# A change to a kernel

A Trainium2 kernel in raw Bass. Each change is traced through the code before it is run; then its result is given, and at the end why.

## The inputs

From the reference program:

~~~python
D_MODEL = 1024
BATCH = 1
SEQ = 512
DEPTH = 1
DEC_BATCH = 1
DEC_SEQ = 64
PAST_LEN = 256
CHUNK = 64
D_MIX = D_MODEL
D_CONV = 3 * D_MIX // 8
CONV_WIDTH = 3
D_POOL = D_MIX // 4
POOL_WINDOWS = (2, 4, 8, 16)
N_POOL_GROUPS = 4
POOL_GROUP = D_POOL // N_POOL_GROUPS
POOL_HIST = max(POOL_WINDOWS) - 1
D_SGU = D_MIX - D_CONV - D_POOL
SGU_HEADS = 4
SGU_HEAD_DIM = D_SGU // SGU_HEADS
SGU_LEN = 128
D_PROJ = 3 * D_CONV + D_POOL + 2 * D_SGU
SPLIT_POINTS = (D_CONV, 2 * D_CONV, 3 * D_CONV, 3 * D_CONV + D_POOL, 3 * D_CONV + D_POOL + D_SGU)
N_GROUPS = 4
EXPERTS_PER_GROUP = 8
N_EXPERTS = N_GROUPS * EXPERTS_PER_GROUP
TOP_K_FINE = 2
D_EXPERT = D_MODEL // 2
EPS = 1e-6
kernel_name = 'hybrid_conv_pool_sgu_hiermoe_stream_step'
_drawn_inputs = setup_inputs
def setup_inputs(seed: int = 0) -> dict:
    key = jax.random.key(seed)
    ks = jax.random.split(key, 24)
    f32 = jnp.float32
    nrm = lambda k, shape, s: (jax.random.normal(k, shape, f32) * s)
    return {
        'x_prompt': nrm(ks[0], (BATCH, SEQ, D_MODEL), 1.0),
        'x_sample': nrm(ks[1], (DEC_BATCH, DEC_SEQ, D_MODEL), 1.0),
        'state_conv': nrm(ks[2], (DEPTH, DEC_BATCH, CONV_WIDTH - 1, D_CONV), 1.0),
        'state_pool': nrm(ks[3], (DEPTH, DEC_BATCH, POOL_HIST, D_POOL), 1.0),
        'norm1_g': 1.0 + nrm(ks[4], (DEPTH, D_MODEL), 0.02),
        'w_in': nrm(ks[5], (DEPTH, D_MODEL, D_PROJ), D_MODEL ** -0.5),
        'conv_w': nrm(ks[6], (DEPTH, CONV_WIDTH, D_CONV), CONV_WIDTH ** -0.5),
        'pool_w': nrm(ks[7], (DEPTH, N_POOL_GROUPS, POOL_GROUP, POOL_GROUP), POOL_GROUP ** -0.5),
        'pool_scale': 1.0 + nrm(ks[8], (DEPTH, D_POOL), 0.02),
        'sgu_w': nrm(ks[9], (DEPTH, SGU_HEADS, SGU_LEN, SGU_LEN), SGU_LEN ** -0.5),
        'sgu_b': 1.0 + nrm(ks[10], (DEPTH, SGU_HEADS, SGU_LEN), 0.02),
        'w_out': nrm(ks[11], (DEPTH, D_MIX, D_MODEL), D_MIX ** -0.5),
        'norm2_g': 1.0 + nrm(ks[12], (DEPTH, D_MODEL), 0.02),
        'router_coarse_w': nrm(ks[13], (DEPTH, D_MODEL, N_GROUPS), D_MODEL ** -0.5),
        'router_coarse_b': nrm(ks[14], (DEPTH, N_GROUPS), 0.01),
        'router_fine_w': nrm(ks[15], (DEPTH, D_MODEL, N_EXPERTS), D_MODEL ** -0.5),
        'router_fine_b': nrm(ks[16], (DEPTH, N_EXPERTS), 0.01),
        'moe_w_gate': nrm(ks[17], (DEPTH, N_EXPERTS, D_MODEL, D_EXPERT), D_MODEL ** -0.5),
        'moe_w_up': nrm(ks[18], (DEPTH, N_EXPERTS, D_MODEL, D_EXPERT), D_MODEL ** -0.5),
        'moe_w_down': nrm(ks[19], (DEPTH, N_EXPERTS, D_EXPERT, D_MODEL), D_EXPERT ** -0.5),
        'final_norm_g': 1.0 + nrm(ks[20], (D_MODEL,), 0.02),
    }
def setup_inputs(seed=0):
    import zlib
    import numpy as np
    out = dict(_drawn_inputs(seed))
    spreads = {}
    factors = {'pool_scale': 15.471,
     'sgu_b': 11.641,
     'router_coarse_b': 11.887,
     'router_fine_b': 14.236,
     'final_norm_g': 25.744,
     'norm2_g': 5.523,
     'state_conv': 4.623}
    for name, (base, spread) in spreads.items():
        noise = np.random.default_rng([zlib.crc32(name.encode()), seed]).standard_normal(out[name].shape)
        drawn = base * np.exp(spread * noise) if base else spread * noise
        out[name] = __import__('jax').numpy.asarray(drawn.astype(out[name].dtype))
    for name, factor in factors.items():
        out[name] = (out[name] * factor).astype(out[name].dtype)
    return out
~~~

## The kernel

This version passes the check below. Parts that the changes do not touch are left out, as marked.

~~~python
import concourse.bass as bass
from concourse import mybir
from concourse.alu_op_type import AluOpType as ALU
F32 = mybir.dt.float32
BF16 = mybir.dt.bfloat16
F32R = mybir.dt.float32r
I32 = mybir.dt.int32
ACT = mybir.ActivationFunctionType
AX = mybir.AxisListType
P = 128
D = 1024
KD = D // P
# ... lines 13 to 23 left out
NG, EPG, NE = 4, 8, 32
# ... lines 25 to 40 left out
NSLOT = 3
# ... lines 42 to 79 left out
def build(nc, x_prompt, x_sample, state_conv, state_pool, norm1_g, w_in, conv_w, pool_w, pool_scale,
# ... lines 81 to 195 left out
    nblk = post("nblk", [P, 3, NE])
    t_o = post("t_o", [P, NOV, NE])
    at_k = post("at_k", [P, 5, NT * 2])
    t_k = post("t_k", [P, NT * 2, MAX_J])
    back = region(routing_at, where["zp"])
    y_hi = [back(f"y_hi{b}", [P, D // 2], F32R) for b in range(2)]
    y_lo = [back(f"y_lo{b}", [P, D // 2], F32R) for b in range(2)]
    home = [back(f"home{b}", [P, T], F32R) for b in range(2)]
    p1 = region(where["zp"], pool_end)
    cbuf = p1("cbuf", [P, 3, T])
    junk = nc.alloc_sbuf_tensor_at("junk", [P, D], F32, offset=where["win_a"])
    junk_last = nc.alloc_sbuf_tensor_at("junk_last", [P, D], F32, offset=where["mixT"])
    yconv = p1("yconv", [P, 3, YC])
    p2 = region(where["zp"], pool_end)
    hn2p = p2("hn2p", [P, 2, D])
    hn2T = [p2("hn2T_0", [P, KD, P]),
            nc.alloc_sbuf_tensor_at("hn2T_1", [P, KD, P], F32, offset=hn2T_at)]
    tri_b = p2("tri_b", [P, P], BF16)
    ones_b = p2("ones_b", [P, P], BF16)
    EARLY = 3
    RAW = 2
    t_g = p2("t_g", [P, NT, NG])
    Mb = p2("Mb", [P, NT + 1, NE], BF16)
    oh_g = p2("oh_g", [P, EARLY, NG])
    t_ge = p2("t_ge", [P, EARLY, NG, EPG])
    sel = p2("sel", [P, EARLY, EPG])
    t_e = p2("t_e", [P, EARLY, EPG])
    oh_k = p2("oh_k", [P, EARLY, 2, EPG])
    oh_both = p2("oh_both", [P, EARLY, EPG])
    p3 = region(where["zp"], pool_end)
    xg = p3("xg", [P, NSLOT, D // 2])
    onehot_s = p3("onehot_s", [P, NT * 2, 2, BLK], F32R)
    onehot_c = p3("onehot_c", [P, NT * 2, NOV])
    onehot_p = p3("onehot_p", [P, NT * 2, 3, NOV], F32R)
    third = region(where["onehot_s"], pool_end)
    y_hi.append(third("y_hi2", [P, D // 2], F32R))
    y_lo.append(third("y_lo2", [P, D // 2], F32R))
    home.append(third("home2", [P, T], F32R))
    xT_past = nc.alloc_sbuf_tensor_at("xT_past", [P, KD // 2, P], F32, offset=where["xg"])
    scaled_x = w1[SPARE][:, 0, 0:2, :].rearrange("p k f -> p (k f)")
    choices = memb[:].rearrange("p t k e -> p (t k) e")
    ps = nc.alloc_psum_tensor("ps", [P, 8, 512], F32)
    def con(name):
        a, b = CONSTS[name]
        return cst[:, a:b]
    ident = con("ident")
    sem = nc.alloc_semaphore
    consts_in, params_in, sguw_in, sgub_in = sem("consts_in"), sem("params_in"), sem("sguw_in"), sem("sgub_in")
    x_in = [sem(f"x_in{j}") for j in range(NT)]
    wi_in = {g: sem(f"wi_in_{g}") for g in "puchb"}
    wi_in_v = [sem(f"wi_in_v{i}") for i in range(4)]
    V_ROWS = [slice(i * KD // 4, (i + 1) * KD // 4) for i in range(4)]
    v_hi, v_lo, wi_hi_ready, wi_lo_ready = sem("v_hi"), sem("v_lo"), sem("wi_hi_ready"), sem("wi_lo_ready")
    hT_hi_ready, hT_lo_ready = sem("hT_hi_ready"), sem("hT_lo_ready")
    wo_hi_ready, wo_lo_ready, mix_hi_ready, mix_lo_ready = (sem("wo_hi_ready"), sem("wo_lo_ready"),
                                                            sem("mix_hi_ready"), sem("mix_lo_ready"))
    g1_in = sem("g1_in")
    poolw_in, router_in, wo_in, gf_in = (sem("poolw_in"), sem("router_in"),
                                                sem("wo_in"), sem("gf_in"))
    zeroed, tri_ready, rw_ready = sem("zeroed"), sem("tri_ready"), sem("rw_ready")
    g2p_in, pick_ready, picked, rows_taken = sem("g2p_in"), sem("pick_ready"), sem("picked"), sem("rows_taken")
    prm_ps, prm_ready, wm_ps, wm_ready = sem("prm_ps"), sem("prm_ready"), sem("wm_ps"), sem("wm_ready")
    hist_ready = sem("hist_ready")
    warm, std1, h_ready, hT_ps = sem("warm"), sem("std1"), sem("h_ready"), sem("hT_ps")
    v_ps, v_ready = sem("v_ps"), sem("v_ready")
    proj_ps, evac_act, evac_dve = sem("proj_ps"), sem("evac_act"), sem("evac_dve")
    sgu_ps, sgu_read, sgu_ready = sem("sgu_ps"), sem("sgu_read"), sem("sgu_ready")
    pooled_ready, pool_ps, pool_ready = sem("pooled_ready"), sem("pool_ps"), sem("pool_ready")
    st_ready, st_ps, st_rows, st_out = sem("st_ready"), sem("st_ps"), sem("st_rows"), sem("st_out")
    wo_ps, x2_ready, std2, hn2_ready = sem("wo_ps"), sem("x2_ready"), sem("std2"), sem("hn2_ready")
    hn2_out = [sem("hn2_out0"), sem("hn2_out1"), sem("hn2_out_last")]
    inv2 = sem("inv2")
    hn2T_ps, hn2T_ready, L_ps, L_ready = sem("hn2T_ps"), sem("hn2T_ready"), sem("L_ps"), sem("L_ready")
    gdiff_ready, gexp_ready, kdiff_ready, kexp_ready = (sem("gdiff_ready"), sem("gexp_ready"),
                                                        sem("kdiff_ready"), sem("kexp_ready"))
    memb_ready, pos_ps, onehot_ready, idx_ps, idx_ready, nov_ready = (
        sem("memb_ready"), sem("pos_ps"), sem("onehot_ready"), sem("idx_ps"), sem("idx_ready"),
        sem("nov_ready"))
    xg_zero, rows_in = sem("xg_zero"), sem("rows_in")
    w1_in = [[sem(f"w1_in{s}_{half}") for half in range(2)] for s in range(NSLOT)]
# ... lines 276 to 282 stand in the diff
                                                    sem("routed"))
    def block_sems(tag):
        return {name: sem(name + tag) for name in ("xT_ps", "xT_ready", "half_ps", "gu_ps", "silu_ready", "h_exp",
                                                   "hexT_ps", "hexT_ready", "dn_ps", "hi_ready", "lo_ready",
                                                   "home_ps", "added")}
    main, spill = block_sems(""), block_sems("_past")
    std3, rstd_ready, scaled, y_done = sem("std3"), sem("rstd_ready"), sem("scaled"), sem("y_done")
    out_ready = [sem(f"out_ready{j}") for j in range(NT)]
    dve_step, act_step = sem("dve_step"), sem("act_step")
    CHUNKS = [("p", 0), ("p", 1)] + [(g, q) for g in "uchb" for q in range(3)]
    NCH = len(CHUNKS)
    MIX_ORDER = (6, 7, 5, 3, 4, 0, 1, 2)
    WO_PIECES = ((1, 4, 6, 5), (1, 6, 8, 5), (0, 0, 2, 8), (0, 2, 4, 8), (0, 4, 6, 8), (0, 6, 8, 11), (1, 0, 2, 11),
                 (1, 2, 4, 11))
    WO_FIRST = 6
    nth = {ch: n for n, ch in enumerate(CHUNKS)}
    ON_ACT = "puc"
    WARM_START = (3, 1)
    def evacuated(eng, n):
        mine = CHUNKS[n][0] in ON_ACT
        count = sum((g in ON_ACT) == mine for g, _ in CHUNKS[:n + 1])
        eng.wait_ge(evac_act if mine else evac_dve, count)
    def pair(n):
        return 2 * (n % 2)
    halves = ((0, 0, HT), (1, HT, T))
    segs = ((0, 0, HT, 0, 0), (1, 0, SEQ - HT, HT, 0), (1, SEQ - HT, HT, SEQ, 1))
    def blocks_past(eng, before, body, after):
        eng.wait_ge(nov_ready, 1)
        count = eng.value_load(nov[0:1, 0:1], min_val=0, max_val=NOV)
        with eng.If(count > 0):
            before()
            with eng.Fori(0, count) as b:
                body(b)
            after(count)
    hn2_last = x_sb[P - DEC:P, NT - 1, :]
    LOGITS_BANK = (6, 7, 6, 3, 6)
    def rows_landed(n):
        return 16 * (n // NSLOT + (n % NSLOT > 0))
# ... lines 321 to 326 stand in the diff
    LAST_ORDER = (0, 1, 2, 3, 4)
    LAST_BANKS = (LOW, HIGH, (0, 1), (2, 3), LOW)
    def places_in_pair(p):
        return (LAST_ORDER, LAST_BANKS) if p == NPAIR - 1 else (ORDER, BANKS)
    SUMMED = 3
    def whole_row(j):
        a, b = LAST_BANKS[j]
        return ps[0:TOK[j], a:b + 1, :].rearrange("p b c -> p (b c)")
    def added_by(p, j):
        return p * NT + places_in_pair(p)[0].index(j) + 1
    with nc.Block() as block:
        @block.sync
        def _(sp):
            x_rows = [x_prompt[0, j * P:(j + 1) * P, :] for j in range(4)] + [x_sample[0]]
            wi_v = w_in[0].rearrange("(k p) n -> p k n", p=P)
            def load_wi_v(i):
                sp.dma_start(wi["v"][:, V_ROWS[i], :], wi_v[:, V_ROWS[i], COL_V:COL_V + D_SGU]).then_inc(wi_in_v[i], 16)
            def load_wi(g, a, n):
                sp.dma_start(wi[g][:], wi_v[:, :, a:a + n]).then_inc(wi_in[g], 16)
            def load_x(j):
                sp.dma_start(x_sb[0:TOK[j], j, :], x_rows[j]).then_inc(x_in[j], 16)
            load_x(0)
            sp.dma_start(gain[:], norm1_g[0:1, :].broadcast_to([P, D])).then_inc(g1_in, 16)
            sp.dma_start(cst[:], consts[:, 0:NKEPT]).then_inc(consts_in, 16)
            load_wi_v(0)
            load_wi_v(1)
            load_x(1)
            load_wi_v(2)
            load_wi_v(3)
            for j in range(2, NT):
                load_x(j)
            sp.dma_start(sguw[:], sgu_w[0].rearrange("h i j -> i h j")).then_inc(sguw_in, 16)
            sp.dma_start(prm[R_CW:R_PS, :], conv_w[0].rearrange("k (q p) -> (k q) p", p=P)).then_inc(params_in, 16)
            sp.dma_start(prm[R_PS:R_SC, :], pool_scale[0].rearrange("(q p) -> q p", p=P)).then_inc(params_in, 16)
            sp.dma_start(prm[R_SC:R_SP, :], state_conv[0, 0].rearrange("r (q p) -> (r q) p", p=P)).then_inc(params_in, 16)
            sp.dma_start(prm[R_SP:R_G2, :], state_pool[0, 0].rearrange("r (q p) -> (r q) p", p=P)).then_inc(params_in, 16)
            sp.dma_start(prm[R_G2:R_ALL, :], norm2_g[0].rearrange("(k p) -> k p", p=P)).then_inc(params_in, 16)
            load_wi("p", COL_P, D_POOL)
            load_wi("u", COL_U, D_SGU)
            for head in range(HEADS):
                for q in range(3):
                    a, b = max(head * HEAD_DIM, q * P), min((head + 1) * HEAD_DIM, (q + 1) * P)
                    if a < b:
                        sp.dma_start(bfull[a - q * P:b - q * P, q, :],
                                     sgu_b[0, head:head + 1, :].broadcast_to([b - a, P])).then_inc(sgub_in, 16)
            sp.wait_ge(zeroed, 2)
            for g in range(4):
                r, a = g // 2, 64 * (g % 2)
                sp.dma_start(pool_wbd[a:a + 64, r, a:a + 64], pool_w[0, g]).then_inc(poolw_in, 16)
            load_wi("c", COL_C, D_CONV)
            load_wi("h", COL_H, D_CONV)
            sp.wait_ge(h_ready, NT)
            sp.dma_start(gain[:], final_g.rearrange("(o d) -> o d", o=1).broadcast_to([P, D])).then_inc(gf_in, 16)
            sp.dma_start(rw[:, :, 0:NG], rc_w[0].rearrange("(k p) e -> p k e", p=P)).then_inc(router_in, 16)
            sp.dma_start(rw[:, :, NG:NG + NE], rf_w[0].rearrange("(k p) e -> p k e", p=P)).then_inc(router_in, 16)
            sp.dma_start(g2p[:], norm2_g[0].rearrange("(p k) -> p k", p=P)).then_inc(g2p_in, 16)
            sp.dma_start(rbias[:, 0:NG], rc_b[0:1, :].broadcast_to([P, NG])).then_inc(router_in, 16)
            sp.dma_start(rbias[:, NG:NG + NE], rf_b[0:1, :].broadcast_to([P, NE])).then_inc(router_in, 16)
            sp.wait_ge(v_ps, NT)
            load_wi("b", COL_B, D_CONV)
            sp.wait_ge(v_ready, NT)
            sp.dma_start(new_sgu_v[0, 0], v_sb[0:DEC, NT - 1, :]).then_inc(st_out, 16)
            gate_v = w_gate[0].rearrange("e (p k) f -> p e (k f)", p=P)
# ... lines 390 to 396 stand in the diff
                                     (gate_v, up_v)[a][:, bass.ds(e, 1), k.start * F:k.stop * F]).then_inc(landed, 16)
            def load_first_quarters(e, s):
                for i, freed in enumerate((quarter_ps, main["half_ps"])):
                    sp.wait_ge(freed, 1)
                    k = slice(i * KD // 4, (i + 1) * KD // 4)
                    for a in range(2):
                        sp.dma_start(w1[s][:, a:a + 1, k, :].rearrange("p a k f -> p a (k f)"),
                                     (gate_v, up_v)[a][:, bass.ds(e, 1), k.start * F:k.stop * F]
                                     ).then_inc((w1_first, w1_in[s][0])[i], 16)
            def load_gate_up(e, s, parts=(0, 1), halves=(0, 1), landed=None):
                for half in halves:
                    k = slice(half * (KD // 2), (half + 1) * (KD // 2))
                    for a in parts:
                        sp.dma_start(w1[s][:, a:a + 1, k, :].rearrange("p a k f -> p a (k f)"),
                                     (gate_v, up_v)[a][:, bass.ds(e, 1), k.start * F:k.stop * F]
                                     ).then_inc((landed or w1_in[s])[half], 16)
            def load_down(e, s, landed=None, second=None):
                for half in range(2):
                    sp.dma_start(wd[s][:, 2 * half:2 * half + 2, :].rearrange("p (o c) d -> p o (c d)", o=1),
                                 down_v[:, bass.ds(e, 1), half, :]
                                 ).then_inc(second if second and half else landed or wd_in[s], 16)
            sp.wait_ge(proj_ps, nth["u", 2] + 1)
            for half in range(2):
                sp.dma_start(wo[:, half, :, :], w_out[0, :, half * (D // 2):(half + 1) * (D // 2)].rearrange(
                    "(k p) n -> p k n", p=P)).then_inc(wo_in, 16)
            sp.wait_ge(st_rows, 2)
            sp.dma_start(new_conv_prompt[0, 0], conv_rows[0:2, :]).then_inc(st_out, 16)
            sp.dma_start(new_conv_sample[0, 0], conv_rows[2:4, :]).then_inc(st_out, 16)
            sp.dma_start(new_pool_prompt[0, 0], pool_rows[0:POOL_HIST, :]).then_inc(st_out, 16)
            sp.dma_start(new_pool_sample[0, 0], pool_rows[POOL_HIST:2 * POOL_HIST, :]).then_inc(st_out, 16)
            sp.wait_ge(st_out, 80)
            sp.wait_ge(proj_ps, NCH)
            sp.wait_ge(evac_dve, 6)
            load_gate_up(0, 0)
            load_down(0, 0)
            load_gate_up(2, 2, parts=(1,), halves=(0,))
            sp.wait_ge(wo_ps, NT)
            load_gate_up(1, 1, parts=(0,))
            load_down(1, 1)
            hn2_v = hn2_rows.rearrange("(t h) d -> t (h d)", h=2)
            def store_hn2(j):
                rows = hn2_last if j == NT - 1 else hn2p[0:TOK[j], j % 2, :]
                sp.wait_ge(hn2_ready, j + 1)
                sp.dma_start(hn2_v[j * P:j * P + TOK[j], :], rows).then_inc(hn2_out[2 if j == NT - 1 else j % 2], 16)
            def load_down_half(e, s, half):
                sp.dma_start(wd[s][:, 2 * half:2 * half + 2, :].rearrange("p (o c) d -> p o (c d)", o=1),
                             down_v[:, bass.ds(e, 1), half, :]).then_inc(wd_in[s], 16)
            store_hn2(0)
            sp.wait_ge(wo_ps, NT + 2)
            load_gate_up(2, 2, parts=(1,), halves=(1,))
            store_hn2(1)
            store_hn2(2)
            sp.wait_ge(wo_ps, NT + 4)
            load_down_half(2, 2, 0)
            sp.wait_ge(wo_ps, 2 * NT)
            load_gate_up(1, 1, parts=(1,), halves=(0,))
            store_hn2(3)
            load_gate_up(1, 1, parts=(1,), halves=(1,))
            load_gate_up(2, 2, parts=(0,))
            store_hn2(4)
            sp.wait_ge(L_ps, NT)
            load_down_half(2, 2, 1)
            sp.wait_ge(picks_ready, 2)
            sp.dma_start(row_ids[:], consts[:, NKEPT:NCONST]).then_inc(rows_in, 16)
            for n in range(NSLOT, NE):
                s, done = n % NSLOT, n - NSLOT + 1
                if n == NSLOT:
                    load_first_quarters(n, s)
                else:
# ... lines 466 to 472 stand in the diff
                sp.wait_ge(main["dn_ps"], done)
                load_down(n, s, second=wd_last if n == NE - 1 else None)
            def before_past():
                sp.wait_ge(main["dn_ps"], LAST)
            def block_past(b):
                sp.wait_ge(spill["dn_ps"], b + 1)
                e = sp.value_load(ovexp[0:1, bass.ds(b, 1)], min_val=0, max_val=NE - 1)
                load_gate_up(e, SPARE, landed=w1_past)
                load_down(e, SPARE, landed=wd_past)
            blocks_past(sp, before_past, block_past, nothing)
            y_tiles = [y_prompt[0, j * P:(j + 1) * P, :] for j in range(4)] + [y_sample[0]]
            for j in range(NT):
                sp.wait_ge(out_ready[j], 1)
                sp.dma_start(y_tiles[j], x_sb[0:TOK[j], j, :]).then_inc(y_done, 16)
            sp.wait_ge(y_done, 16 * NT)
        @block.gpsimd
        def _(pool):
            nc.gpsimd.memset(gated[:], 0.0).then_inc(zeroed, 1)
            nc.gpsimd.memset(pool_wbd[:], 0.0).then_inc(zeroed, 1)
            nc.gpsimd.memset(zc[:], 0.0).then_inc(zeroed, 1)
            nc.gpsimd.memset(zp[:], 0.0).then_inc(zeroed, 1)
            evacuated(pool, nth["p", 1])
            nc.gpsimd.tensor_copy(poolst[:, :, 0:POOL_HIST], zp[:, :, SEQ:SEQ + POOL_HIST])
            nc.gpsimd.tensor_copy(poolst[:, :, POOL_HIST:], zp[:, :, ZP - POOL_HIST:ZP]).then_inc(st_ready, 1)
            evacuated(pool, nth["h", 2])
            nc.gpsimd.tensor_copy(convst[:, :, 0:2], zc[:, :, SEQ:SEQ + CONV_HIST])
            nc.gpsimd.tensor_copy(convst[:, :, 2:4], zc[:, :, ZC - CONV_HIST:ZC]).then_inc(st_ready, 1)
            for par, tiles in enumerate((2, 2, 1)):
                pool.wait_ge(hn2_out[par], 16 * tiles)
            pool.wait_ge(xg_zero, 1)
            pool.wait_ge(idx_ready, 1)
            def gather(out, at, landed):
                nc.gpsimd.indirect_dma_start(
                    out=out, out_offset=None, in_=hn2_rows,
                    in_offset=bass.IndirectOffsetOnAxis(ap=at, axis=0),
                    bounds_check=2 * T - 1, oob_is_err=False).then_inc(landed, 16)
            for n in range(1, NE):
                s = n % NSLOT
                if n >= NSLOT:
                    pool.wait_ge(main["xT_ps"], n - NSLOT + 1)
                gather(xg[:, s, :], idx[:, n:n + 1], xg_in[s])
            def before_past():
                pool.wait_ge(idx_ready, 2)
                pool.wait_ge(main["xT_ps"], LAST)
            def block_past(b):
                pool.wait_ge(spill["dn_ps"], b + 1)
                nc.gpsimd.tensor_copy(idc_x[:], idx[:, bass.ds(NE + b, 1)]).then_inc(idc_ready, 1)
                pool.wait_ge(idc_ready, b + 1)
                pool.sem_inc(idc_seen, 1)
                gather(xg[:, SPARE, :], idc_x[:], xg_past)
            blocks_past(pool, before_past, block_past, nothing)
            pool.wait_ge(gf_in, 16)
            pool.wait_ge(main["added"], (NPAIR - 1) * NT + 1)
            nc.gpsimd.tensor_tensor(scaled_x, x_sb[:, 0, :], gain[:], ALU.mult).then_inc(scaled, 1)
        @block.scalar
        def _(act):
            steps = [0]
            def link(ins):
                steps[0] += 1
                ins.then_inc(act_step, 1)
                act.wait_ge(act_step, steps[0])
            def std(j, col, done, rows=None):
                n = TOK[j]
                out = hn2p[:, j % 2, :] if (col == 3 and j < NT - 1) else junk_of[col]
                link(nc.scalar.activation(out[0:n, :], x_sb[0:n, j, :] if rows is None else rows, ACT.Square,
                                          accum_out=small[0:n, col, j:j + 1]))
                nc.scalar.activation(small[0:n, col + 1, j:j + 1], small[0:n, col, j:j + 1], ACT.Sqrt,
                                     bias=small[0:n, 28, 0:1], scale=1.0 / D).then_inc(done, 1)
            junk_of = {0: junk, 3: junk_last, 6: xg[:].rearrange("p s d -> p (s d)")[:, 0:D]}
            def round_hT(j, halves=(0, 1)):
                n, t = TOK[j], slice(j * P, j * P + TOK[j])
                for h in halves:
                    act.wait_ge(hT_ps, 2 * j + h + 1)
                    nc.scalar.copy(hT_hi[:, 4 * h:4 * h + 4, t],
                                   ps[:, pair(j) + h, 0:4 * n].rearrange("p (k t) -> p k t", k=4)).then_inc(hT_hi_ready, 1)
            def take_v(j):
                act.wait_ge(v_ps, j + 1)
                nc.scalar.copy(v_sb[0:TOK[j], j, :], ps[0:TOK[j], 4 + j % 2, 0:D_SGU]).then_inc(v_ready, 1)
            def round_wi(n):
                if n >= NCH:
# ... lines 553 to 692 left out
            blocks_past(act, nothing, block_past, nothing)
# ... lines 694 to 710 left out
        def _(dve):
# ... lines 712 to 1076 left out
            def low_last(n, buf):
                ts(home[buf][:], row_ids[:], row_of[:, n:n + 1], None, ALU.is_equal).then_inc(home_last, 1)
# ... lines 1079 to 1136 left out
            blocks_past(dve, nothing, block_past, nothing)
# ... lines 1138 to 1157 left out
        def _(pe):
# ... lines 1159 to 1266 left out
            def output(half, *tiles, between=nothing):
# ... lines 1268 to 1274 left out
                for i, k in enumerate(MIX_ORDER):
# ... lines 1276 to 1287 left out
                    between(i)
# ... lines 1289 to 1314 left out
            def between(j):
# ... lines 1316 to 1321 left out
            for j in range(NT):
                output(1, j, between=between(j))
# ... lines 1324 to 1372 left out
            def transpose_x(S, s, landed, need):
                pe.wait_ge(landed, need)
                for c in range(KD // 2):
                    last = nc.tensor.transpose(ps[:, 0, c * P:(c + 1) * P], xg[:, s, c * P:(c + 1) * P], ident)
                last.then_inc(S["xT_ps"], 1)
            def gate_up(S, n, s, landed, need, xT=xT, between=nothing):
                pe.wait_ge(S["xT_ready"], n + 1)
                for k in range(KD):
                    if k % (KD // 2) == 0:
                        pe.wait_ge(landed[k // (KD // 2)], need)
                    lhs = xT[:, k % 4, 64 * (k // 4):64 * (k // 4) + 64]
                    for h in range(2):
                        last = mm(ps[64 * h:64 * h + 64, 1, :], lhs, w1[s][:, :, k, h * (F // 2):(h + 1) * (F // 2)],
                                  start=(k == 0), stop=(k == KD - 1))
                    if k == KD // 4 - 1 and S is main and n == 0:
                        last.then_inc(quarter_ps, 1)
                    if k == KD // 2 - 1:
                        last.then_inc(S["half_ps"], 1)
                    if k == KD - 1:
                        last.then_inc(S["gu_ps"], 1)
                    between(k)
            def transpose_act(S, n):
                pe.wait_ge(S["h_exp"], n + 1)
                for c in range(2):
                    last = nc.tensor.transpose(ps[:, 2, c * P:(c + 1) * P], hexp[:, c:F // 2:2], ident)
                last.then_inc(S["hexT_ps"], 1)
            def down(S, n, s, landed, need, last_half=None):
                pe.wait_ge(S["hexT_ready"], n + 1)
                pe.wait_ge(landed, need)
                for c in range(F // P):
                    if last_half and c == F // P // 2:
                        pe.wait_ge(last_half, 16)
                    lhs = hexT[:, c % 2, 64 * (c // 2):64 * (c // 2) + 64]
                    for h in range(2):
                        last = mm(ps[64 * h:64 * h + 64, 3, :], lhs, wd[s][:, c, h * 512:(h + 1) * 512],
                                  start=(c == 0), stop=(c == F // P - 1))
                last.then_inc(S["dn_ps"], 1)
            def send_home(S, bufs, j, banks, residual=False):
                n, t = TOK[j], slice(j * P, j * P + TOK[j])
                if residual:
                    for h in range(2):
                        mm(ps[0:n, banks[h], :], ident[0:n, 0:n], x_sb[0:n, j, h * (D // 2):(h + 1) * (D // 2)], start=True,
                           stop=False)
                steps = [(buf, y) for buf in bufs for y in (y_hi, y_lo)]
                for i, (buf, y) in enumerate(steps):
                    for h in range(2):
                        r = slice(64 * h, 64 * h + 64)
                        last = mm(ps[0:n, banks[h], :], home[buf][r, t], y[buf][r, :], start=(i == 0 and not residual),
                                  stop=(i == len(steps) - 1))
                last.then_inc(S["home_ps"], 1)
            def home_pair(p, j):
                if j == places_in_pair(p)[0][0]:
                    pe.wait_ge(main["lo_ready"], 2 * p + 2)
                if j >= 3:
                    pe.wait_ge(main["added"], added_by(p, j - 3))
                if p and j <= 1:
                    pe.wait_ge(main["added"], added_by(p - 1, j + 3))
                send_home(main, (2 * p % 3, (2 * p + 1) % 3), j, places_in_pair(p)[1][j])
            def last_sums():
                p, b_1, b_2 = NPAIR - 1, (NE - 2) % 3, (NE - 1) % 3
                def part(j, buf, y, start=False, stop=False):
                    n, t = TOK[j], slice(j * P, j * P + TOK[j])
                    for h in range(2):
                        r = slice(64 * h, 64 * h + 64)
                        last = mm(ps[0:n, LAST_BANKS[j][h], :], home[buf][r, t], y[buf][r, :], start=start, stop=stop)
                    if stop:
                        last.then_inc(main["home_ps"], 1)
                pe.wait_ge(main["added"], p * NT)
                for j in range(3):
                    part(j, b_1, y_hi, start=True)
                    part(j, b_1, y_lo)
                pe.wait_ge(home_last, 1)
                pe.wait_ge(main["hi_ready"], NE)
                for j in range(3):
                    part(j, b_2, y_hi)
                pe.wait_ge(main["lo_ready"], NE)
                for j in range(3):
                    part(j, b_2, y_lo, stop=True)
                for j in (3, 4):
                    if j == 4:
                        pe.wait_ge(main["added"], added_by(p, 0))
                    send_home(main, (b_1, b_2), j, LAST_BANKS[j], residual=True)
            def turn(n):
                p, second = n // 2 - 1, n % 2
# ... lines 1457 to 1463 stand in the diff
                        rows_of_places(6, 0, NE, onehot_v)
# ... lines 1465 to 1471 stand in the diff
                if n == 0:
                    pe.wait_ge(gates_ready, 1)
                    rows_of_places(6, NE, 2 * NE, onehot_g)
                if n == 1:
                    pe.wait_ge(onehot_ready, 4)
                    rows_of_places(5, 0, 3 * NOV, onehot_p)
                if n == NE - 1:
                    home_pair(p, 3)
                transpose_act(main, n)
                if n == NE - 1:
                    home_pair(p, 4)
                if p >= 0 and not second:
                    pe.wait_ge(main["added"], added_by(p, 2))
                if 0 < n < NE - 1:
                    transpose_x(main, (n + 1) % NSLOT, xg_in[(n + 1) % NSLOT], rows_landed(n + 1))
                if n == NE - 1:
                    down(main, n, s, wd_in[s], need - 16, last_half=wd_last)
                else:
                    down(main, n, s, wd_in[s], need)
                if n == 0:
                    transpose_x(main, 1, xg_in[1], rows_landed(1))
            transpose_x(main, 0, rows_taken, 1)
            for n in range(LAST):
                turn(n)
            def before_past():
                pe.sem_inc(spill["dn_ps"], 1)
                pe.wait_ge(main["added"], (LAST // 2 - 1) * NT)
                pe.wait_ge(main["xT_ready"], LAST + 1)
                pe.wait_ge(main["lo_ready"], LAST)
            def block_past(b):
                transpose_x(spill, SPARE, xg_past, 16 * b + 16)
                gate_up(spill, b, SPARE, w1_past, 32 * b + 32, xT_past)
                transpose_act(spill, b)
                down(spill, b, SPARE, wd_past, 32 * b + 32)
                pe.wait_ge(spill["lo_ready"], b + 1)
                for j in range(NT):
                    if j in (2, 3):
                        pe.wait_ge(spill["added"], b * NT + 2 * j - 3)
                    send_home(spill, (LAST % 3,), j, (LOW, HIGH)[j % 2])
            def after_past(count):
                pe.wait_ge(spill["added"], count * NT)
            blocks_past(pe, before_past, block_past, after_past)
            for n in range(LAST, NE):
                turn(n)
            last_sums()
_INS = ["x_prompt", "x_sample", "state_conv", "state_pool", "norm1_g", "w_in", "conv_w", "pool_w", "pool_scale",
        "sgu_w", "sgu_b", "w_out", "norm2_g", "router_coarse_w", "router_coarse_b", "router_fine_w",
        "router_fine_b", "moe_w_gate", "moe_w_up", "moe_w_down", "final_norm_g"]
_OUTS = [(1, SEQ, D), (1, DEC, D), (1, 1, CONV_HIST, D_CONV), (1, 1, POOL_HIST, D_POOL),
         (1, 1, CONV_HIST, D_CONV), (1, 1, POOL_HIST, D_POOL), (1, 1, DEC, D_SGU)]
def kernel(**inputs):
    import numpy as np
    import concourse.bacc as bacc
    from concourse.bass_utils import run_bass_kernel_spmd
    nc = bacc.Bacc("TRN2", target_bir_lowering=False, num_devices=1)
    arrays, args = {}, []
    for name in _INS:
        a = np.ascontiguousarray(inputs[name])
        arrays[f"in_{name}"] = a
        args.append(nc.dram_tensor(f"in_{name}", a.shape, mybir.dt.from_np(a.dtype), kind="ExternalInput").ap())
    arrays["in_constants"] = constant_tile()
    args.append(nc.dram_tensor("in_constants", (P, NCONST), F32, kind="ExternalInput").ap())
    for i, shape in enumerate(_OUTS):
        args.append(nc.dram_tensor(f"out_{i}", shape, F32, kind="ExternalOutput").ap())
    build(nc, *args)
    r = run_bass_kernel_spmd(nc, [arrays], core_ids=[0])
    return tuple(r.results[0][f"out_{i}"] for i in range(len(_OUTS)))
~~~

## The check

Each version is built for the chip and then run in the instruction-level simulator with its race detector on. The run must end, and the outputs must be finite and agree with the reference within bounds. A version can fail by a data race, a semaphore race, a deadlock, NaN or inf, wrong values, a read of memory that it has not written, or a refusal by the build. The simulator fills memory that was never written with NaN and refuses most reads of bytes that still belong to an earlier tile. The race detector takes semaphore waits and drains, with what follows from them, as order. Queue order serves between TensorE's matmuls and transposes, except in the row-tile case below; on another engine it does not order a compute instruction's write after an earlier compute instruction's read, whatever the distance. It also counts as data races, when nothing orders them, two engines on one PSUM bank and 32-partition quadrant, reads included; two matmuls from different row tiles of one tiling mode into one bank and quadrant; and two Pool instructions in which different Q7 cores both read or both write the same 16 partitions, the cores being counted from each operand's start partition. A wait on an engine's compute instruction covers its earlier compute instructions. Most reads of SBUF or PSUM bytes last written under another tensor's name are refused, padding included.

## Change 1, to the kernel above

~~~diff
--- before.py
+++ after.py
@@ -276,7 +276,7 @@
     wd_in = [sem(f"wd_in{s}") for s in range(NSLOT)]
     xg_in = [sem(f"xg_in{s}") for s in range(NSLOT)]
     w1_first, quarter_ps = sem("w1_first"), sem("quarter_ps")
-    w1_last, wd_last, home_last = sem("w1_last"), sem("wd_last"), sem("home_last")
+    w1_last, wd_last, home_last = [sem(f"w1_last{i}") for i in range(4)], sem("wd_last"), sem("home_last")
     w1_past, wd_past, xg_past = [sem(f"w1_past{half}") for half in range(2)], sem("wd_past"), sem("xg_past")
     idc_ready, idc_seen = sem("idc_ready"), sem("idc_seen")
     picks_ready, rows_ready, gates_ready, routed = (sem("picks_ready"), sem("rows_ready"), sem("gates_ready"),
@@ -321,6 +321,7 @@
     def nothing(*_):
         return None
     NPAIR = NE // 2
+    BY_QUARTERS = NE - 4
     ORDER = (2, 0, 1, 3, 4)
     LOW, HIGH = (4, 5), (6, 7)
     BANKS = (LOW, HIGH, (0, 3), LOW, HIGH)
@@ -390,7 +391,7 @@
             up_v = w_up[0].rearrange("e (p k) f -> p e (k f)", p=P)
             down_v = w_down[0].rearrange("e (h p r) d -> p e h (r d)", p=P, r=2)
             def load_last_quarters(e, s):
-                for k0, landed in ((KD // 2, w1_in[s][1]), (3 * KD // 4, w1_last)):
+                for k0, landed in ((KD // 2, w1_in[s][1]), (3 * KD // 4, w1_last[e - BY_QUARTERS])):
                     k = slice(k0, k0 + KD // 4)
                     for a in range(2):
                         sp.dma_start(w1[s][:, a:a + 1, k, :].rearrange("p a k f -> p a (k f)"),
@@ -466,7 +467,7 @@
                     sp.wait_ge(main["half_ps"], done)
                     load_gate_up(n, s, halves=(0,))
                 sp.wait_ge(main["gu_ps"], done)
-                if n == NE - 1:
+                if n >= BY_QUARTERS:
                     load_last_quarters(n, s)
                 else:
                     load_gate_up(n, s, halves=(1,))
@@ -1457,7 +1458,7 @@
                 s, need = n % NSLOT, 32 * (n // NSLOT + 1)
                 def last_turn(k):
                     if k == 3 * KD // 4 - 1:
-                        pe.wait_ge(w1_last, 32)
+                        pe.wait_ge(w1_last[n - BY_QUARTERS], 32)
                 def first_turn(k):
                     if k == 1:
                         pe.wait_ge(rows_ready, 1)
@@ -1465,7 +1466,7 @@
                 if n == NSLOT:
                     pe.wait_ge(w1_first, 32)
                 gate_up(main, n, s, w1_in[s], need,
-                        between=last_turn if n == NE - 1 else first_turn if n == 0 else nothing)
+                        between=last_turn if n >= BY_QUARTERS else first_turn if n == 0 else nothing)
                 if p >= 0 and n < NE - 1:
                     for j in ((2, 0, 1), (3, 4))[second]:
                         home_pair(p, j)
~~~

### Trace

1. The hunks, in order.
 - Hunk 1: `w1_last` becomes a list of four semaphores.
 - Hunk 2: `BY_QUARTERS = NE - 4`, which is 28.
 - Hunk 3: `load_last_quarters` signals `w1_last[e - BY_QUARTERS]` for rows k 6 and 7 of `w1[s]`.
 - Hunk 4: the SP loop takes that function for n 28 to 31 instead of 31 only.
 - Hunk 5: `last_turn` waits on `w1_last[n - BY_QUARTERS]`.
 - Hunk 6: `gate_up` gets `last_turn` as `between` for n 28 to 31.

2. Hunk 1, the budget. Does the chip still have enough semaphores? The printed allocations up to `xg_in` come to 100. The rest up to `idc_seen` bring 111, the next four 115, two sets of thirteen 141, and the tail through `act_step` 152. Three more give 155. The Trainium skill's overview gives 256 per NeuronCore, of which some are reserved, so the 155 likely fit.

3. Hunk 1, the type. Does any place still use the list as one semaphore? The printed uses are the tuple in `load_last_quarters` and the wait in `last_turn`, and both now index it. `wd_last` and `home_last` keep their places in the unpacking, because the list is one element of three.

4. Hunk 2, scope. `BY_QUARTERS` sits in `build` beside `NPAIR`, before `nc.Block()`, so every closure sees it. Indices: n = 28, 29, 30, 31 give 0, 1, 2, 3. The callers pass Python integers. The spill's register `e` goes to `load_gate_up`, never to `load_last_quarters`, so no register indexes a list.

5. Hunk 3, coverage. For n = 28, s = 1. The first pass has k0 = 4, slice 4:6, with two DMAs to `w1_in[1][1]`. The second has k0 = 6, slice 6:8, with two DMAs to `w1_last[0]`. With `load_gate_up(n, s, halves=(0,))` for rows 0 to 3, all eight rows of both matrices are written. The operand forms are those already printed for n = 31: `bass.ds(e, 1)` and `k.start * F:k.stop * F`.

6. Counts on `w1_in[s][1]`. Does a quarter load lower the total that `need` expects? The whole half made two DMAs of 16, one per `a`. The third quarter also makes two of 16. For s = 1, n = 1, 4, ..., 28 are ten loads, 320 in all. `need` at 28 is 32 * (28 // 3 + 1) = 320. For n = 31 it is 352, after eleven loads. For n = 29 (s = 2) and n = 30 (s = 0) the totals are 320 and 352, matching 32 * 10 and 32 * 11. At a middle trip, n = 13 (s = 1), five loads give 160 and `need` is 160.

7. Could increments of two trips mix on `w1_in[1][1]`? The load for n = 31 follows `sp.wait_ge(main["gu_ps"], done)` with done = 29. That is reached only after turn 28, whose matmuls followed the wait for 320. All earlier increments are therefore in before the next ones start. Each `w1_last[i]` receives exactly two DMAs, 32 in all, and has one wait at 32, so no partial count can meet it.

8. Hunks 5 and 6, the reads. In `gate_up` the wait at k = 4 is `pe.wait_ge(landed[k // (KD // 2)], need)`, covering rows 4 and 5. `between(k)` runs after the matmuls of k, and `3 * KD // 4 - 1` is 5, so the wait on `w1_last` stands before rows 6 and 7. Turn 29 waits on `w1_last[1]`, the semaphore SP signals for e = 29. `n` is the parameter of `turn`, so the closure holds the right trip. Turn 0 still takes `first_turn`, since 0 is below 28.

9. Write after read on the slot. Quarters for n = 28 go into rows 4 to 7 of `w1[1]`, last read by turn 25. SP has waited for `gu_ps` of 26, which turn 25's final matmul supplies. The same wait gives 27, 28 and 29 for the next three.

10. Deadlock. Could the new PE wait hold the increments SP needs before those loads? Turn 28 needs quarters issued after `gu_ps` 26 and `dn_ps` 26 at most, from earlier turns. The loads for 30 and 31 need at most `dn_ps` 29, from turn 28. SP issues both DMA groups with no wait between, so nothing circular is added.

11. The spill. Its writes to `w1[SPARE]` follow `sp.wait_ge(main["dn_ps"], LAST)`, and its reads use `w1_past`. The definitions of `LAST` and `SPARE` are left out, but that wait comes after the `gate_up` of every earlier turn on PE, and those matmuls already contain the `w1_last` waits. No main load of quarters uses a spill semaphore.

12. No fault was met. The riskiest new access is the read of rows 6 and 7 in turns 28 to 30, closed by `pe.wait_ge(w1_last[n - BY_QUARTERS], 32)`. The totals on `w1_in[s][1]` stay at 32 per trip. The forecast is that the version passes.

Verdict before the run: it passes the check (chance of passing: 96 in 100).

### Result

The version passed the check. It also gave the right result on a Trainium2 chip.

## Why change 1 passed

A near version failed with a semaphore race:

~~~text
SemaphoreRace: PE (I-5338) waits for semaphore $202 w1_last >= 32, which can be met by SP (I-489) (incremented it to 16), SP (I-490) (incremented it to 32) and also by SP (I-511) (incremented it to 80), SP (I-512) (incremented it to 96): on hardware the wait may pass after either.
~~~

From that version to this one:

~~~diff
--- before.py
+++ after.py
@@ -277,5 +277,5 @@
     xg_in = [sem(f"xg_in{s}") for s in range(NSLOT)]
     w1_first, quarter_ps = sem("w1_first"), sem("quarter_ps")
-    w1_last, wd_last, home_last = sem("w1_last"), sem("wd_last"), sem("home_last")
+    w1_last, wd_last, home_last = [sem(f"w1_last{i}") for i in range(4)], sem("wd_last"), sem("home_last")
     w1_past, wd_past, xg_past = [sem(f"w1_past{half}") for half in range(2)], sem("wd_past"), sem("xg_past")
     idc_ready, idc_seen = sem("idc_ready"), sem("idc_seen")
@@ -392,5 +392,5 @@
             down_v = w_down[0].rearrange("e (h p r) d -> p e h (r d)", p=P, r=2)
             def load_last_quarters(e, s):
-                for k0, landed in ((KD // 2, w1_in[s][1]), (3 * KD // 4, w1_last)):
+                for k0, landed in ((KD // 2, w1_in[s][1]), (3 * KD // 4, w1_last[e - BY_QUARTERS])):
                     k = slice(k0, k0 + KD // 4)
                     for a in range(2):
@@ -1459,5 +1459,5 @@
                 def last_turn(k):
                     if k == 3 * KD // 4 - 1:
-                        pe.wait_ge(w1_last, 32 * (n - BY_QUARTERS + 1))
+                        pe.wait_ge(w1_last[n - BY_QUARTERS], 32)
                 def first_turn(k):
                     if k == 1:
~~~

The risk is that loads for several trips are in flight at once. SP issues trip n's quarters after `sp.wait_ge(main["gu_ps"], done)` with done = n - 2: 26, 27, 28 and 29 for n = 28 to 31. Counts up to 28 come from turns before 28, so trips 28, 29 and 30 can all be issued before turn 28 reaches its wait. Only trip 31 needs turn 28.

In the near version all four trips incremented one `w1_last`, and turn 28 waited for `32 * (n - BY_QUARTERS + 1)`, which is 32. The message names exactly this. I-489 and I-490 raise it to 16 and 32. I-511 and I-512 raise it to 80 and 96, the fifth and sixth DMAs, which is trip 30. The wait could pass on later trips' increments while rows 6 and 7 of `w1[1]` were still landing.

Here `w1_last[e - BY_QUARTERS]` gets two DMAs in all, and `pe.wait_ge(w1_last[n - BY_QUARTERS], 32)` needs both. The deciding rule is the message's, and the Trainium skill's DMA page states the same one: two DMAs in flight on one semaphore can fill each other's count, so where a wait counts only some of the DMAs in flight, each in-flight slot needs its own. `w1_in[s][1]` stays shared over trips safely, because its next load on a slot waits for the turn that consumed the previous one.

The trace in hindsight. Step 7 decided it: each `w1_last[i]` gets 32 in all and has one wait at 32, and the reused `w1_in[1][1]` is separated by `gu_ps` 29. It did not work out that three trips can be in flight, which is why separate semaphores are needed. Recounted: 152 semaphores plus 3 give 155, and the totals 320, 352 and 160 agree with `need`. Step 11 rests on the left-out `LAST` and `SPARE`, and step 10 passed over how the spill loop interleaves with trip 31's load; the pass and the chip run show no fault there for the inputs used.

To carry over. When a change makes a completion semaphore serve several DMA trips, find how many trips the issuer can start before the first wait passes; a rising threshold on one shared semaphore does not identify the trip where a later trip's increments are ordered neither after the wait nor after the increments it counts, while one semaphore per in-flight trip does.
